# A change to a kernel

A Trainium2 kernel in raw Bass. Each change is traced through the code before it is run; then its result is given, and at the end why.

## The inputs

From the reference program:

~~~python
D_MODEL = 1024
BATCH = 1
SEQ = 256
DEPTH = 2
N_MIXERS = 2
N_A_LAYERS = (DEPTH + 1) // 2
N_B_LAYERS = DEPTH // 2
Q_BLOCK = 128
SB_HEADS = 16
SB_HEAD_DIM = D_MODEL // SB_HEADS
DSA_HEADS = 16
DSA_LATENT = 128
DSA_V_DIM = D_MODEL // DSA_HEADS
IDX_HEADS = 8
IDX_DIM = 64
TOPK_MAX = 256
DSA_IN = DSA_HEADS * DSA_LATENT + DSA_LATENT + IDX_HEADS * IDX_DIM + IDX_DIM + IDX_HEADS
NUM_BUCKETS = 32
MAX_DISTANCE = 128
FFN_DIM = 2816
CONV_W = 3
RMS_EPS = 1e-6
NEG = -1e30
DEPTH_2 = 1
MIX_WIDTH = D_MODEL
ATTN_HEAD_DIM = 64
ATTN_WIDTH = MIX_WIDTH // 2
ATTN_HEADS = ATTN_WIDTH // ATTN_HEAD_DIM
ATTN_KV_HEADS = ATTN_HEADS // 4
ATTN_KV_WIDTH = ATTN_KV_HEADS * ATTN_HEAD_DIM
WINDOW = 128
ATTN_BLOCK = 128
HGRN_KEY_DIM = 128
HGRN_WIDTH = MIX_WIDTH - ATTN_WIDTH
HGRN_HEADS = HGRN_WIDTH // HGRN_KEY_DIM
HGRN_VAL_DIM = HGRN_WIDTH // HGRN_HEADS
HGRN_KEY_WIDTH = HGRN_HEADS * HGRN_KEY_DIM
CHUNK = 64
IN_COLS = sum(IN_SPLITS)
CONV_WIDTH = 3
N_MOD = 6
EPS = 1e-6
def setup_inputs(seed=0):
    out = dict(first_inputs(seed))
    for name, value in second_inputs(seed + 1).items():
        if name != "x":
            out[name + "_2"] = value
    return out
def setup_inputs(seed=0):
    import zlib
    import numpy as np
    out = dict(_drawn_inputs(seed))
    spreads = {}
    factors = {'ada_b': 3.166,
     'norm_mix': 2.838,
     'dsa_q_norm': 8.0,
     'dsa_k_norm': 8.0,
     'ffn_conv_b': 8.0,
     'mix_norm_g_2': 4.412,
     'b_in_2': 4.715,
     'attn_sinks_2': 64.0,
     'attn_out_g_2': 27.07,
     'hgrn_lb_logits_2': 8.0,
     'hgrn_out_g_2': 8.0,
     'ffn_norm_g_2': 3.934,
     'conv_b_2': 22.126}
    for name, (base, spread) in spreads.items():
        noise = np.random.default_rng([zlib.crc32(name.encode()), seed]).standard_normal(out[name].shape)
        drawn = base * np.exp(spread * noise) if base else spread * noise
        out[name] = __import__('jax').numpy.asarray(drawn.astype(out[name].dtype))
    for name, factor in factors.items():
        out[name] = (out[name] * factor).astype(out[name].dtype)
    return out
~~~

## The kernel

This version passes the check below. Parts that the changes do not touch are left out, as marked.

~~~python
from contextlib import ExitStack
import numpy as np
import concourse.bass as bass
from concourse import mybir
F32 = mybir.dt.float32
BF16 = mybir.dt.bfloat16
I32 = mybir.dt.int32
ACT = mybir.ActivationFunctionType
ALU = mybir.AluOpType
AXX = mybir.AxisListType.X
T = 256
D = 1024
P = 128
KC = D // P
SLAB = 256
NSLOT = 6
NMOD = 6
# ... lines 18 to 23 stand in the diff
IH, ID = 8, 64
# ... lines 25 to 30 left out
HH = 4
# ... lines 32 to 46 left out
    def next(self, k=1):
        self.n += k
        return self.value()
    def value(self, ago=0):
        return self.by * (self.n - ago)
# ... lines 52 to 58 left out
def build(nc, A, out):
    es = ExitStack()
    with es:
        def sb(name, shape, dt=F32):
            return es.enter_context(nc.sbuf_tensor(name, shape, dt))
        sems = {}
        def sem(name, by=1):
            s = es.enter_context(nc.semaphore(name))
            sems[name] = (s, by)
            return s
        slot = [sb(f"slot{s}", [P, KC, SLAB]) for s in range(NSLOT)]
        ada_slot = [sb(f"ada_slot{k}", [P, D]) for k in range(KC)]
# ... lines 71 to 77 stand in the diff
        mod = sb("mod", [P, NMOD * KC])
        gain = sb("gain", [P, 2 * KC])
# ... lines 80 to 84 left out
        ident = sb("ident", [P, P])
# ... lines 86 to 91 stand in the diff
        qT = sb("qT", [P, 2, T])
        kT = sb("kT", [P, 2, T])
        vtok = sb("vtok", [P, 2, T])
        att_work = sb("att_work", [P, 8, 384])
# ... lines 96 to 104 left out
        fm = sb("fm", [P, 6, T])
# ... lines 106 to 119 left out
        kb = sb("kb", [P, 2])
# ... lines 121 to 127 stand in the diff
        fm_flat = fm.rearrange("p c t -> p (c t)")
        score, cross = fm_flat[:, 0:D], fm_flat[:, D:D + HH * P]
        lb = sb("lb", [P, HH])
        omlb = sb("omlb", [P, HH])
        same_b = sb("same_b", [P, 6, P], BF16)
        cg, cv, sg = ffn_work[:, 0, :, :], ffn_work[:, 1, :, :], ffn_work[:, 2, :, :]
# ... lines 134 to 136 left out
        PS = es.enter_context(nc.psum_tensor("PS", [P, 8, 512], F32))
        unit_full = [sem(f"unit_full{u}") for u in range(4)]
        unit_read = [sem(f"unit_read{u}") for u in range(4)]
        slot_loaded = [sem(f"slot_loaded{s}", 16) for s in range(NSLOT)]
        slot_used = [sem(f"slot_used{s}") for s in range(NSLOT)]
        ada_loaded = [sem(f"ada_loaded{k}", 16) for k in range(KC)]
        ada_used = [sem(f"ada_used{k}") for k in range(KC)]
        c_loaded = sem("c_loaded", 16)
        params_loaded = sem("params_loaded", 16)
        x_loaded = sem("x_loaded", 16)
# ... lines 147 to 152 stand in the diff
        mod_ready = sem("mod_ready")
# ... lines 154 to 178 left out
        lb_diff = sem("lb_diff")
# ... lines 180 to 195 left out
        ada_b, norm_mix, norm_ffn = A["ada_b"], A["norm_mix"], A["norm_ffn"]
# ... lines 197 to 231 left out
        def col(name, c=0, n=1):
            return pcol[:, place[name] + c:place[name] + c + n]
# ... lines 234 to 250 left out
        FIRST, AFTER_OUT, AFTER_FFN = (KC,), (2, 2, 2, 2), (4, 2, 2)
        block = es.enter_context(nc.Block())
        @block.sync
        def _(sp):
# ... lines 255 to 262 left out
            def load_ada(l, n, ks=range(KC)):
                for k in ks:
                    c = bk(f"ada_used{k}")
                    if c.n:
                        sp.wait_ge(ada_used[k], c.value())
                    c.next()
                    sp.dma_start(ada_slot[k][:, :], ada_w[l][k * P:(k + 1) * P, bass.ds(n * D, D)])\
                        .then_inc(ada_loaded[k], 16)
# ... lines 271 to 274 left out
            def load_ffn_step(l, i, g):
                slot_free(g)
                load(g, slot[g][:, :, :], kslab(w_up[l])[:, :, bass.ds(i * SLAB, SLAB)])
                slot_free(g + 1)
                load(g + 1, slot[g + 1][:, :, :], kslab(w_up[l])[:, :, bass.ds(i * SLAB + FF, SLAB)])
                slot_free(g + 2)
                load(g + 2, slot[g + 2].rearrange("p k n -> p (k n)").rearrange("p (r n) -> p r n", r=2),
# ... lines 282 to 294 stand in the diff
            def load_qkv(i, which=range(3)):
                for s in which:
# ... lines 297 to 367 left out
        def _(pool):
            def step(ins):
                step.n += 1
                ins.then_inc(pool_step, 1)
                pool.wait_ge(pool_step, step.n)
            step.n = 0
            step(pool.memset(ident[:, :], 0.0))
            step(pool.affine_select(out=ident[:, :], in_=ident[:, :], compare_op=ALU.not_equal, fill=1.0,
# ... lines 376 to 381 stand in the diff
                                    base=0, pattern=[[-1, P]], channel_multiplier=1))
            step(pool.memset(strict_b[:, :], 0.0))
            pool.affine_select(out=strict_b[:, :], in_=strict_b[:, :], compare_op=ALU.is_gt, fill=NEG,
                               base=0, pattern=[[1, P]], channel_multiplier=-1).then_inc(consts_ready, 1)
            step(pool.memset(flip[:, :], 0.0))
            step(pool.affine_select(out=flip[:, :], in_=flip[:, :], compare_op=ALU.not_equal, fill=1.0,
                                    base=1 - P, pattern=[[1, P]], channel_multiplier=1))
# ... lines 389 to 420 left out
        def _(pe):
            bk = Book(sems)
            mm = pe.matmul
            def fill(u):
                c = bk(f"unit_full{u}")
                if c.n:
                    pe.wait_ge(unit_read[u], c.value())
                return c.next()
            def arrived(s, k=1):
# ... lines 430 to 452 stand in the diff
                for k in range(KC):
                    if by_chunk:
                        pe.wait_ge(h_ready, bk("h_ready").next())
                    last = mm(PS[:, bank, half * T:half * T + T], slot[s][:, k, m * P:(m + 1) * P], x[:, k, :],
                              start=k == 0, stop=k == KC - 1)
# ... lines 458 to 463 stand in the diff
                        last = mm(PS[:, 2 * OUT_UNITS[l][n] + m, 0:T], slot[OUT_SLOTS[l][n]][:, k, m * P:(m + 1) * P],
                                  oT[:, k, :], start=k == 0, stop=k == KC - 1)
                        if frees is not None:
                            last.then_inc(slot_used[frees], 1)
                            frees = None
                return last
            def out_start(l, n, chunks, frees=None):
# ... lines 471 to 477 stand in the diff
                        arrived(OUT_SLOTS[l][n])
# ... lines 479 to 484 stand in the diff
                    fill(2 + j_odd)
                    last = project(4 + 2 * j_odd, g, j_odd, hT, first_frees=gate_frees, by_chunk=by_chunk)
                    if j_odd:
                        last.then_inc(slot_used[g], 1)
                    project(5 + 2 * j_odd, g + 1, j_odd, hT).then_inc(unit_full[2 + j_odd], 1)
                def down(j_odd, g, start=False, stop=False, first_frees=None):
# ... lines 491 to 495 left out
                    for c in range(KC):
                        last = mm(PS[:, c // 2, (c % 2) * T:(c % 2) * T + T],
                                  w[:, j_odd * D + c * P:j_odd * D + (c + 1) * P], act[:, j_odd, :],
# ... lines 499 to 526 stand in the diff
            fill(0)
# ... lines 528 to 540 left out
            for t in range(2):
# ... lines 542 to 555 stand in the diff
                fill(1)
                project(2, 1, 0, hT, first_frees=frees)
                project(3, 1, 1, hT).then_inc(unit_full[1], 1)
            def sb_value():
                arrived(2)
                fill(1)
                for tt in range(2):
                    for k in range(KC):
                        last = mm(PS[:, 2 + tt, 0:SLAB], hT[:, k, tt * P:(tt + 1) * P], slot[2][:, k, :],
                                  start=k == 0, stop=k == KC - 1)
                        if tt == 0 and k == 0:
                            last.then_inc(slot_used[1], 1)
                last.then_inc(unit_full[1], 1)
            def sb_scores(first):
                if first:
                    was_read(0)
                for m in range(2):
                    fill(2 + m)
                    for lo_t, hi_t, lo_k in ((0, T, 0), (T, T + P, P)):
                        for e in range(2):
                            b, lo = 4 + 2 * m + e, 64 * e
                            last = mm(PS[:, b, lo_t:hi_t], kT[lo:lo + 64, m, lo_k:lo_k + P], qT[lo:lo + 64, m, lo_k:T],
# ... lines 578 to 586 left out
            def sb_suffix(frees):
                for m in range(2):
                    fill(2 + m)
                    for e in range(2):
# ... lines 591 to 597 left out
                        last = mm(PS[:, b, T:T + P], neg_tri[:, :], esp[:, h, T:T + P], start=False, stop=True,
                                  skip_group_check=True)
                    last.then_inc(unit_full[2 + m], 1)
            def sb_mix():
                fill(0)
                for m in range(2):
                    was_read(2 + m)
                    for lo_p, hi_p, lo_t, tt in ((0, T, 0, 0), (T, T + P, P, 1)):
                        for e in range(2):
                            h, lo = 2 * m + e, 64 * e
# ... lines 608 to 614 stand in the diff
                sb_scores(i == 0)
                if i < 3:
                    sb_query()
                else:
                    pe.wait_ge(small_loaded, 16 * N_SMALL_DMAS)
                    fill(0)
                    for t in range(2, NROW):
                        n = tile_rows[t]
                        pe.transpose(PS[:, (t - 2) // 4, (t - 2) % 4 * P:(t - 2) % 4 * P + n], prow[0:n, t, :],
# ... lines 624 to 630 stand in the diff
                sb_mix()
# ... lines 632 to 644 stand in the diff
            project(1, 3, 1, hT).then_inc(unit_full[0], 1)
# ... lines 646 to 648 left out
            project(3, 4, 1, hT).then_inc(unit_full[1], 1)
            arrived(5, 2)
            fill(2)
            project(4, 5, 0, hT, first_frees=4)
            project(5, 5, 1, hT).then_inc(unit_full[2], 1)
            fill(3)
            for tt in range(2):
                for k in range(KC):
                    last = mm(PS[:, 6, tt * IH:(tt + 1) * IH], hT[:, k, tt * P:(tt + 1) * P], wi_w[:, k, :],
                              start=k == 0, stop=k == KC - 1)
                    if tt == 0 and k == 0:
                        last.then_inc(slot_used[5], 1)
# ... lines 661 to 733 left out
            was_read(1)
            out_start(1, 0, KC - 1)
# ... lines 736 to 746 stand in the diff
                arrived(s)
                fill(u)
                project(2 * u, s, 0, hT, first_frees=frees)
                project(2 * u + 1, s, 1, hT).then_inc(unit_full[u], 1)
# ... lines 751 to 828 left out
            pair(5, 0, 4)
            pair(0, 1, 5)
            pair(1, 0, 0)
            window_keys(1)
            was_read(0)
            was_read(1)
            window_scores(0, 2)
            pair(3, 0, None)
# ... lines 837 to 876 left out
            out_start(2, 1, 4)
# ... lines 878 to 885 stand in the diff
                tt = u - 2
                for c in range(KC):
                    if u == 2:
                        pe.wait_ge(scaled_ready, 6 * KC + c + 1)
# ... lines 890 to 893 left out
        def _(act_e):
            bk = Book(sems)
            def full(u):
                act_e.wait_ge(unit_full[u], bk(f"unit_full{u}").next())
            def skip(u, k=1):
                bk(f"unit_full{u}").next(k)
            def link(ins):
                ins.then_inc(act_step, 1)
                act_e.wait_ge(act_step, bk("act_step").next())
            def root(dst, ps):
# ... lines 904 to 930 stand in the diff
                    act_e.activation(sg[:, odd, :], cg[:, odd, :], ACT.Silu).then_inc(silu_ready, 1)
                skip(0)
# ... lines 933 to 938 stand in the diff
                    for odd in (0, 1, 0, 1):
                        chunk(odd)
# ... lines 941 to 945 left out
            for u in (1, 2):
                full(u)
                act_e.activation(xT[:, 4 * u - 4:4 * u, :].rearrange("p (b i) t -> p b (i t)", b=2),
# ... lines 949 to 955 stand in the diff
            sb_query()
            skip(1, 2)
            for i in range(4):
# ... lines 959 to 964 left out
                for m in range(2):
                    buf = esp[:, 2 * m:2 * m + 2, :]
                    act_e.activation(buf, buf, ACT.Ln, bias=1.0).then_inc(e_ready[m], 1)
                if i < 3:
# ... lines 969 to 975 stand in the diff
                        .then_inc(unit_read[2 + m], 1)
# ... lines 977 to 988 stand in the diff
            full(2)
            act_e.activation(fm[:, 4:6, :], PS[:, 4:6, 0:T], ACT.Copy).then_inc(unit_read[2], 1)
# ... lines 991 to 1032 left out
            for _ in range(3):
# ... lines 1034 to 1036 left out
                read_q(1)
# ... lines 1038 to 1050 stand in the diff
                    c = place["b_in"] + name_at // P + 2 * i + m
                    last = act_e.activation(dst[:, (2 * i + m) * T:(2 * i + m + 1) * T], PS[:, 2 * u + m, 0:T], func,
                                            bias=pcol[:, c:c + 1])
# ... lines 1054 to 1123 left out
            act_e.activation(sq_flat[:, 0:D].rearrange("p (b n) -> p b n", b=2), PS[:, 2:4, :], ACT.Square,
                             scale=P ** -0.5)
# ... lines 1126 to 1132 stand in the diff
        def _(dve):
            bk = Book(sems)
            def full(u):
                dve.wait_ge(unit_full[u], bk(f"unit_full{u}").next())
            def skip(u, k=1):
                bk(f"unit_full{u}").next(k)
            def link(ins):
                ins.then_inc(dve_step, 1)
                dve.wait_ge(dve_step, bk("dve_step").next())
            def ada(l, n, ks):
                cbase = KC if l == 2 else 0
                dst = ada_acc[:, bass.ds(n * D, D)]
                for k in ks:
                    dve.wait_ge(ada_loaded[k], bk(f"ada_loaded{k}").next())
                    c = cond[:, cbase + k:cbase + k + 1]
                    if k == 0:
                        ins = dve.tensor_scalar(dst, ada_slot[k][:, :], c, None, ALU.mult)
                    else:
                        dve.wait_ge(ada_used[k - 1], bk(f"ada_used{k - 1}").value())
# ... lines 1152 to 1180 stand in the diff
                    for m in range(2):
                        c = 2 * n + m
                        ins = dve.scalar_tensor_tensor(xT[:, c, :], PS[:, 2 * u + m, 0:T],
# ... lines 1184 to 1194 stand in the diff
                    if both and c.n:
                        dve.wait_ge(act_ready[odd], c.value())
                    for dst, ps, off in parts:
                        dve.tensor_scalar(dst, ps[:, 0:T], dcol(f"conv2_{l}", j + off), dcol(f"convb_{l}", j + off),
                                          ALU.mult, ALU.add).then_inc(dve_step, 1)
                        st.next()
                    for n, (dst, ps, off) in enumerate(parts):
                        dve.wait_ge(dve_step, st.value(len(parts) - 1))
                        dve.scalar_tensor_tensor(dst[:, 1:T], ps[:, 0:T - 1], dcol(f"conv1_{l}", j + off), dst[:, 1:T],
                                                 ALU.mult, ALU.add).then_inc(dve_step, 1)
                        st.next()
                    for n, (dst, ps, off) in enumerate(parts):
                        dve.wait_ge(dve_step, st.value(len(parts) - 1 - n))
# ... lines 1208 to 1220 stand in the diff
                        bk(f"act_ready{odd}").next()
                        dve.wait_ge(unit_read[2 + odd], bk(f"unit_full{2 + odd}").value())
                        dve.tensor_tensor(act[:, odd, :], sg[:, odd, :], cv[:, odd, :], ALU.mult).then_inc(act_ready[odd], 1)
# ... lines 1224 to 1246 stand in the diff
                    if c == 3:
# ... lines 1248 to 1258 left out
            for t in range(2):
                n = tile_rows[t]
# ... lines 1261 to 1268 stand in the diff
                dve.tensor_copy(kT[:, :, :], PS[:, 2:4, 0:T]).then_inc(unit_read[1], 1)
# ... lines 1270 to 1275 left out
            for i in range(4):
# ... lines 1277 to 1287 left out
                else:
                    full(0)
                    dve.tensor_copy(rel_cols[:, :], PS[0:H, 1, 384:384 + NBUCKET]).then_inc(rel_cols_ready, 1)
                    for t in range(2, NROW):
                        n = tile_rows[t]
# ... lines 1293 to 1299 stand in the diff
                full(0)
                dst = oT_flat[:, i * (2 * T):(i + 1) * (2 * T)].rearrange("p (c t) -> p c t", c=2)
                dve.tensor_scalar(dst, PS[:, 0:2, 0:T], 1.0, None, ALU.mult).then_inc(unit_read[0], 1)
# ... lines 1303 to 1315 stand in the diff
            full(1)
            dve.tensor_copy(fm[:, 2:4, :], PS[:, 2:4, 0:T]).then_inc(unit_read[1], 1)
# ... lines 1318 to 1326 left out
            for pair in range(IH // 2):
# ... lines 1328 to 1330 left out
                for e in range(2):
                    h = 2 * pair + e
                    for tt, (lo, hi) in enumerate(((0, P), (P, 384))):
# ... lines 1334 to 1336 left out
                        else:
                            dve.wait_ge(dve_step, st.value(1))
                            ins = dve.scalar_tensor_tensor(acc, r, w, acc, ALU.mult, ALU.add)
# ... lines 1340 to 1402 left out
            for i in range(3):
# ... lines 1404 to 1409 left out
                logits(1, i + 1)
# ... lines 1411 to 1422 stand in the diff
            b_at = place["b_in"]
            segs = ((0, P), (P, 384))
            def diff(n):
# ... lines 1426 to 1428 left out
                if size == P:
                    b, e = (x.rearrange("p (h t) -> p h t", h=HH) for x in (hb, decay[0]))
                    ins = dve.tensor_tensor(e[:, :, 0:P], b[:, :, 0:P], b[:, :, P - 1:P].to_broadcast([P, HH, P]),
                                            ALU.subtract)
                else:
                    b, e = (x.rearrange("p (n w) -> p n w", w=2 * size) for x in (hb, decay[n % 3]))
                    ins = dve.tensor_tensor(e, b, b[:, :, size - 1:size].to_broadcast([P, D // (2 * size), 2 * size]),
# ... lines 1436 to 1549 left out
            for c in range(4):
                ins = dve.scalar_tensor_tensor(oT[:, c, :], oT[:, c, :], col("attn_out_g", c), rstd[:, :],
# ... lines 1552 to 1559 left out
            for h in range(HH):
                ins = dve.scalar_tensor_tensor(oT[:, 4 + h, :], oT[:, 4 + h, :], col("hgrn_out_g", h),
                                               sq_flat[:, D + h * T:D + (h + 1) * T], ALU.mult, ALU.mult)
# ... lines 1563 to 1569 stand in the diff
                full(u)
# ... lines 1571 to 1593 left out
~~~

## The check

Each version is built for the chip and then run in the instruction-level simulator with its race detector on. The run must end, and the outputs must be finite and agree with the reference within bounds. A version can fail by a data race, a semaphore race, a deadlock, NaN or inf, wrong values, a read of memory that it has not written, or a refusal by the build. The simulator fills memory that was never written with NaN and refuses most reads of bytes that still belong to an earlier tile.

## Change 1, to the kernel above

~~~diff
--- before.py
+++ after.py
@@ -18,6 +18,9 @@
 FF = 2816
 FJ = FF // P
 FSTEPS = FF // SLAB
+XW = T + 4
+MOD_STEPS = {5: 0, 8: 2}
+ADA_STEPS = [[divmod(n, KC) for n in range(5 * s, min(5 * s + 5, NMOD * KC))] for s in range(10)]
 OUT_SLOTS = ((3, 4, 5, 2), (3, 4, 5, 2), (2, 3, 4, 5))
 OUT_UNITS = ((0, 1, 0, 1), (0, 1, 0, 1), (0, 3, 1, 2))
 H, DL = 16, 128
@@ -71,7 +74,8 @@
         xT = sb("xT", [P, KC, T])
         hT = sb("hT", [P, KC, T])
         oT = sb("oT", [P, KC, T])
-        sq = sb("sq", [P, KC, T])
+        xg = sb("xg", [P, KC, XW])
+        sq = xg.rearrange("p c t -> p (c t)")[:, 0:KC * T].rearrange("p (c t) -> p c t", c=KC)
         k_sq = sb("k_sq", [P, T])
         rstd = sb("rstd", [P, T])
         ada_acc = sb("ada_acc", [P, NMOD * D])
@@ -86,6 +90,9 @@
         ident_b = sb("ident_b", [P, P], BF16)
         eps_col = sb("eps_col", [P, 1])
         ones = sb("ones", [P, P])
+        lane = sb("lane", [P, 32])
+        msum = sb("msum", [P, 2 * KC])
+        cc = sb("cc", [P, 4])
         neg_ones = sb("neg_ones", [P, P])
         neg_tri = sb("neg_tri", [P, P])
         strict_b = sb("strict_b", [P, P], BF16)
@@ -121,7 +128,10 @@
         vi_bias = sb("vi_bias", [P, P + HH * P])
         sink_e = sb("sink_e", [P, 2, 2, 2])
         hq, hf, hg, hgi, hk, hb = (ada_acc[:, n * D:(n + 1) * D] for n in range(6))
-        sq_flat = sq.rearrange("p c t -> p (c t)")
+        sq_flat = xg.rearrange("p c t -> p (c t)")
+        raw = fm[:, 0:4, :].rearrange("p (o m) t -> p o m t", o=2)
+        mod_tmp = fm[:, 4:6, :].rearrange("p v (c j) -> p v c j", j=32)
+        mod_tmp_2 = att_work.rearrange("p h n -> p (h n)")[:, 2560:3072].rearrange("p (v c j) -> p v c j", v=2, j=32)
         bias0_flat = bias0.rearrange("p h n -> p (h n)")
         decay = (hf, bias0_flat[:, 0:D], bias0_flat[:, D:2 * D])
         decayed = ada_slot
@@ -147,6 +157,13 @@
         pool_step = sem("pool_step")
         consts_ready = sem("consts_ready")
         sq_ready = sem("sq_ready")
+        xg_ready = sem("xg_ready")
+        stat_full = sem("stat_full")
+        rstd_ready = sem("rstd_ready")
+        gain_ready = sem("gain_ready")
+        mods_full = sem("mods_full")
+        mods_read = sem("mods_read")
+        down_part = sem("down_part")
         x_part_ready = sem("x_part_ready")
         scaled_ready = sem("scaled_ready")
         h_ready = sem("h_ready")
@@ -282,13 +299,11 @@
                      w_down[l][bass.ds(i * SLAB, SLAB), :].rearrange("(r p) n -> p r n", p=P))
             def load_ffn(l):
                 load_ffn_step(l, 0, 0)
-                if l < 2:
-                    load_ada(l + 1, 0)
-                for i in range(5):
-                    for half in range(2):
-                        load_ffn_step(l, i * 2 + 1 + half, 3 - 3 * half)
-                        if l < 2:
-                            load_ada(l + 1, i + 1, range(4 * half, 4 * half + 4))
+                for n in range(10):
+                    load_ffn_step(l, n + 1, 3 - 3 * (n % 2))
+                    if l < 2:
+                        for v, k in ADA_STEPS[n]:
+                            load_ada(l + 1, v, (k,))
             def load_rows(group, loaded):
                 for t, row, n, rows_of in group:
                     sp.dma_start(prow[row:row + n, t, :], rows_of).then_inc(loaded, 16)
@@ -376,6 +391,10 @@
                                     base=0, pattern=[[-1, P]], channel_multiplier=1))
             step(pool.tensor_copy(ident_b[:, :], ident[:, :]))
             step(pool.memset(ones[:, :], 1.0))
+            step(pool.memset(lane[:, :], 0.0))
+            for n in range(4):
+                step(pool.affine_select(out=lane[:, :], in_=lane[:, :], compare_op=ALU.not_equal, fill=1.0,
+                                        base=-32 * n, pattern=[[-1, 32]], channel_multiplier=1))
             step(pool.memset(eps_col[:, :], EPS))
             step(pool.memset(neg_ones[:, :], -1.0))
             step(pool.affine_select(out=neg_tri[:, :], in_=neg_ones[:, :], compare_op=ALU.is_ge, fill=0.0,
@@ -430,23 +449,26 @@
                 pe.wait_ge(slot_loaded[s], bk(f"slot_loaded{s}").next(k))
             def was_read(u, ago=0):
                 pe.wait_ge(unit_read[u], bk(f"unit_full{u}").value(ago))
-            def mods(l, first, count, free_slot=None, u=3):
-                fill(u)
-                pe.wait_ge(ada_used[KC - 1], bk(f"ada_used{KC - 1}").next(count))
-                for v in range(first * KC, (first + count) * KC):
-                    last = mm(PS[:, 2 * u, v:v + 1], ada_acc[:, v * P:(v + 1) * P], ones[:, 0:1], start=True, stop=True)
-                    if v == 0 and free_slot is not None:
-                        last.then_inc(slot_used[free_slot], 1)
-                last.then_inc(unit_full[u], 1)
-            def norm(parts, free_slot=None):
-                fill(2)
+            def mods(v, u):
+                c = bk("mods_full")
+                if c.n:
+                    pe.wait_ge(mods_read, c.value())
+                c.next()
+                pe.wait_ge(ada_used[KC - 1], bk(f"ada_used{KC - 1}").next(2))
+                for i in range(2):
+                    acc = ada_acc[:, (v + i) * D:(v + i + 1) * D].rearrange("p (c j) -> p c j", c=KC)
+                    for n in range(4):
+                        last = mm(PS[32 * n:32 * n + 32, 2 * u + i, T:2 * T], ones[:, 0:32], acc[:, :, 32 * n:32 * n + 32],
+                                  start=True, stop=True, skip_group_check=True)
+                last.then_inc(mods_full, 1)
+            def norm(parts, bank=4, free_slot=None):
                 for c in range(KC):
                     if c in np.cumsum((0,) + parts):
                         pe.wait_ge(sq_ready, bk("sq_ready").next())
-                    last = mm(PS[:, 4, 0:T], ones[:, :], sq[:, c, :], start=c == 0, stop=c == KC - 1)
+                    last = mm(PS[:, bank, 0:T], ones[:, :], hT[:, c, :], start=c == 0, stop=c == KC - 1)
                     if c == 0 and free_slot is not None:
                         last.then_inc(slot_used[free_slot], 1)
-                last.then_inc(unit_full[2], 1)
+                last.then_inc(stat_full, 1)
             def h_wait():
                 pe.wait_ge(h_ready, bk("h_ready").next(KC))
             def project(bank, s, m, x, first_frees=None, half=0, by_chunk=False):
@@ -458,6 +480,15 @@
                     if k == 0 and first_frees is not None:
                         last.then_inc(slot_used[first_frees], 1)
                 return last
+            def project_raw(bank, s, m, first_frees=None, by_chunk=False):
+                for k in range(KC):
+                    if by_chunk:
+                        pe.wait_ge(xg_ready, bk("xg_ready").next())
+                    last = mm(PS[:, bank, 0:T + 1], slot[s][:, k, m * P:(m + 1) * P], xg[:, k, 0:T + 1],
+                              start=k == 0, stop=k == KC - 1)
+                    if k == 0 and first_frees is not None:
+                        last.then_inc(slot_used[first_frees], 1)
+                return last
             def out_products(l, n, chunks, frees=None):
                 for m in range(2):
                     for k in chunks:
@@ -471,7 +502,7 @@
                 arrived(OUT_SLOTS[l][n])
                 fill(OUT_UNITS[l][n])
                 out_products(l, n, range(chunks), frees=frees)
-            def out_projection(l, started=()):
+            def out_projection(l, started=(), after_first=None):
                 for n in range(len(OUT_SLOTS[l])):
                     done = started[n] if n < len(started) else 0
                     if not done:
@@ -479,6 +510,8 @@
                         fill(OUT_UNITS[l][n])
                     out_products(l, n, range(done, KC), frees=OUT_SLOTS[l][n - 1] if n else None)\
                         .then_inc(unit_full[OUT_UNITS[l][n]], 1)
+                    if n == 0 and after_first is not None:
+                        after_first()
             def ffn(l):
                 a_cnt = [bk("act_ready0"), bk("act_ready1")]
                 def up(j_odd, g, gate_frees=None, by_chunk=False):
@@ -499,28 +532,41 @@
                                   start=start and c % 2 == 0, stop=stop, skip_group_check=True)
                         if c == 0 and first_frees is not None:
                             last.then_inc(slot_used[first_frees], 1)
+                        if c in (1, 5) and stop:
+                            last.then_inc(down_part, 1)
                         if c == 3 and stop:
                             last.then_inc(unit_full[0], 1)
                     return last
-                def step(g, old):
+                def step(g, old, first=False):
                     arrived(g)
                     arrived(g + 1)
-                    up(0, g)
+                    up(0, g, by_chunk=first)
                     down(1, old).then_inc(act_used[1], 1)
                     up(1, g, gate_frees=old + 2)
                     arrived(g + 2)
                     down(0, g, first_frees=g + 1).then_inc(act_used[0], 1)
+                def up_raw(j_odd):
+                    fill(2 + j_odd)
+                    last = project_raw(4 + 2 * j_odd, 0, j_odd, by_chunk=not j_odd)
+                    if j_odd:
+                        last.then_inc(slot_used[0], 1)
+                    else:
+                        was_read(0)
+                        norm(AFTER_OUT, bank=0, free_slot=OUT_SLOTS[l][-1])
+                    project_raw(5 + 2 * j_odd, 1, j_odd).then_inc(unit_full[2 + j_odd], 1)
                 arrived(0)
                 arrived(1)
-                up(0, 0, by_chunk=True)
-                up(1, 0)
+                up_raw(0)
+                up_raw(1)
                 arrived(2)
                 fill(0)
                 fill(1)
                 down(0, 0, start=True, first_frees=1).then_inc(act_used[0], 1)
-                for _ in range(5):
-                    step(3, 0)
-                    step(0, 3)
+                for n in range(10):
+                    if l < 2 and n in MOD_STEPS:
+                        was_read(2)
+                        mods(MOD_STEPS[n], 2)
+                    step(3 - 3 * (n % 2), 3 * (n % 2), first=n == 0)
                 down(1, 0, stop=True).then_inc(unit_full[1], 1)
             pe.wait_ge(consts_ready, 1)
             pe.wait_ge(c_loaded, 16 * len(C_ROWS))
@@ -542,14 +588,13 @@
                 n = tile_rows[t]
                 last = pe.transpose(PS[:, 0, t * P:t * P + n], prow[0:n, t, :], ident[0:n, 0:n])
             last.then_inc(unit_full[0], 1)
+            was_read(2)
             norm(FIRST)
-            mods(0, 1, 1)
-            mods(0, 0, 1)
-            h_wait()
-            def sb_query():
+            mods(0, 3)
+            def sb_query(by_chunk=False):
                 arrived(0)
                 fill(0)
-                project(0, 0, 0, hT)
+                project(0, 0, 0, hT, by_chunk=by_chunk)
                 project(1, 0, 1, hT).then_inc(unit_full[0], 1)
             def sb_key(frees=None):
                 arrived(1)
@@ -608,7 +653,7 @@
                             last = mm(PS[lo:lo + 64, m, lo_t:T], vtok[:, tt, h * 64:h * 64 + 64], prob[:, h, lo_p:hi_p],
                                       start=tt == 0, stop=tt == 1, skip_group_check=True)
                 last.then_inc(unit_full[0], 1)
-            sb_query()
+            sb_query(by_chunk=True)
             sb_key(frees=0)
             sb_value()
             for i in range(4):
@@ -624,7 +669,8 @@
                                      ident[0:n, 0:n])
                     pe.transpose(PS[0:H, 1, 384:384 + NBUCKET], rel_rows[:, :], ident[0:NBUCKET, 0:NBUCKET])\
                         .then_inc(unit_full[0], 1)
-                    mods(0, 2, 3, u=1)
+                    was_read(1)
+                    mods(2, 1)
                 sb_suffix(0 if i < 3 else None)
                 if i < 3:
                     sb_key()
@@ -632,13 +678,13 @@
                 if i < 3:
                     sb_value()
             was_read(0)
-            out_projection(0)
-            norm(AFTER_OUT, free_slot=OUT_SLOTS[0][-1])
-            mods(0, 5, 1)
+            was_read(3)
+            out_projection(0, after_first=lambda: mods(4, 3))
             ffn(0)
-            mods(1, 0, 3, free_slot=2)
-            norm(AFTER_FFN)
-            mods(1, 3, 3)
+            was_read(2)
+            norm(AFTER_FFN, free_slot=2)
+            was_read(3)
+            mods(4, 3)
             arrived(3)
             fill(0)
             project(0, 3, 0, hT, by_chunk=True)
@@ -736,11 +782,11 @@
             mix(1)
             was_read(1)
             out_projection(1, started=(KC - 1,))
-            norm(AFTER_OUT, free_slot=OUT_SLOTS[1][-1])
             ffn(1)
-            mods(2, 0, 3, free_slot=2)
-            norm(AFTER_FFN)
-            mods(2, 3, 3)
+            was_read(2)
+            norm(AFTER_FFN, free_slot=2)
+            was_read(3)
+            mods(4, 3)
             h_wait()
             pe.wait_ge(band_ready, 1)
             def pair(s, u, frees):
@@ -878,8 +924,8 @@
             out_start(2, 2, 4)
             pe.wait_ge(mixed_ready, 1)
             out_projection(2, started=(4, 4, 4))
-            norm(AFTER_OUT, free_slot=OUT_SLOTS[2][-1])
             ffn(2)
+            was_read(2)
             norm(AFTER_FFN)
             for u in (2, 3):
                 fill(u)
@@ -904,27 +950,41 @@
                 full(2)
                 link(act_e.activation(dst, ps, ACT.Ln, bias=eps_col[:, :]))
                 act_e.activation(dst, dst, ACT.Exp, scale=-0.5).then_inc(unit_read[2], 1)
-            def norm(shift, parts, units=OUT_UNITS[0]):
+            def norm_root(bank):
+                act_e.wait_ge(stat_full, bk("stat_full").next())
+                link(act_e.activation(rstd[:, :], PS[:, bank, 0:T], ACT.Ln, bias=eps_col[:, :]))
+                act_e.activation(rstd[:, :], rstd[:, :], ACT.Exp, scale=-0.5).then_inc(rstd_ready, 1)
+            def shifted(shift):
+                for c in range(KC):
+                    act_e.wait_ge(scaled_ready, bk("scaled_ready").next())
+                    act_e.activation(hT[:, c, :], hT[:, c, :], ACT.Identity, bias=mod[:, shift * KC + c:shift * KC + c + 1])\
+                        .then_inc(h_ready, 1)
+            def squares(c, k):
+                act_e.activation(hT[:, c:c + k, :], xT[:, c:c + k, :], ACT.Square, scale=D ** -0.5).then_inc(sq_ready, 1)
+            def norm_raw(units):
+                act_e.wait_ge(gain_ready, bk("gain_ready").next())
+                for n in range(4):
+                    skip(units[n])
+                    act_e.wait_ge(unit_read[units[n]], bk(f"unit_full{units[n]}").value())
+                    for c in (2 * n, 2 * n + 1):
+                        act_e.activation(xg[:, c, 0:T], xT[:, c, :], ACT.Copy, scale=gain[:, KC + c:KC + c + 1])\
+                            .then_inc(xg_ready, 1)
+                    squares(2 * n, 2)
+                norm_root(0)
+            def norm(shift, parts):
                 c = 0
                 for n, k in enumerate(parts):
                     if parts == FIRST:
                         act_e.wait_ge(unit_read[2], bk("unit_full2").value())
-                    elif parts == AFTER_OUT:
-                        skip(units[n])
-                        act_e.wait_ge(unit_read[units[n]], bk(f"unit_full{units[n]}").value())
                     elif n == 1:
                         act_e.wait_ge(x_part_ready, bk("x_part_ready").next())
                     else:
                         act_e.wait_ge(unit_read[n // 2], bk(f"unit_full{n // 2}").value())
-                    act_e.activation(sq[:, c:c + k, :], xT[:, c:c + k, :], ACT.Square, scale=D ** -0.5).then_inc(sq_ready, 1)
+                    squares(c, k)
                     c += k
-                root(rstd[:, :], PS[:, 4, 0:T])
-                if shift is None:
-                    return
-                for c in range(KC):
-                    act_e.wait_ge(scaled_ready, bk("scaled_ready").next())
-                    act_e.activation(hT[:, c, :], hT[:, c, :], ACT.Identity, bias=mod[:, shift * KC + c:shift * KC + c + 1])\
-                        .then_inc(h_ready, 1)
+                norm_root(4)
+                if shift is not None:
+                    shifted(shift)
             def ffn(l):
                 def chunk(odd):
                     act_e.wait_ge(conv_ready, bk("conv_ready").next())
@@ -933,6 +993,7 @@
                 skip(1)
                 chunk(0)
                 skip(2)
+                shifted(3)
                 chunk(1)
                 skip(3)
                 for _ in range(5):
@@ -949,7 +1010,6 @@
                                  PS[:, 2 * u:2 * u + 2, :], ACT.Copy).then_inc(unit_read[u], 1)
             skip(0)
             norm(0, FIRST)
-            skip(3, 2)
             def sb_query():
                 full(0)
                 act_e.activation(qT[:, :, :], PS[:, 0:2, 0:T], ACT.Copy, scale=0.125).then_inc(unit_read[0], 1)
@@ -969,7 +1029,6 @@
                     sb_query()
                 else:
                     skip(0)
-                    skip(1)
                 for m in range(2):
                     full(2 + m)
                     act_e.activation(prob[:, 2 * m:2 * m + 2, :], PS[:, 4 + 2 * m:6 + 2 * m, 0:384], ACT.Exp)\
@@ -977,12 +1036,9 @@
                 skip(0)
                 if i < 3:
                     skip(1, 2)
-            norm(3, AFTER_OUT)
-            skip(3)
+            norm_raw(OUT_UNITS[0])
             ffn(0)
-            skip(3)
             norm(0, AFTER_FFN)
-            skip(3)
             full(0)
             act_e.activation(fm[:, 0:2, :], PS[:, 0:2, 0:T], ACT.Copy).then_inc(unit_read[0], 1)
             skip(1)
@@ -1038,13 +1094,11 @@
                 read_p(0)
                 softmax(1)
             read_p(1)
-            norm(3, AFTER_OUT)
+            norm_raw(OUT_UNITS[1])
             ffn(1)
-            skip(3)
             act_e.wait_ge(lb_diff, 1)
             act_e.activation(lb[:, :], lb[:, :], ACT.Sigmoid).then_inc(lb_ready, 1)
             norm(0, AFTER_FFN)
-            skip(3)
             def gate(dst, name_at, u, func, i):
                 full(u)
                 for m in range(2):
@@ -1126,7 +1180,7 @@
             act_e.activation(oT_flat[:, D:2 * D].rearrange("p (b n) -> p b n", b=2), PS[:, 2:4, :], ACT.Copy)\
                 .then_inc(unit_read[1], 1)
             root(sq_flat[:, D:2 * D].rearrange("p (b n) -> p b n", b=2), PS[:, 4:6, :])
-            norm(3, AFTER_OUT, units=OUT_UNITS[2])
+            norm_raw(OUT_UNITS[2])
             ffn(2)
             norm(None, AFTER_FFN)
         @block.vector
@@ -1152,29 +1206,38 @@
                         ins = dve.scalar_tensor_tensor(dst, ada_slot[k][:, :], c, dst, ALU.mult, ALU.add)
                     bk(f"ada_used{k}").next()
                     ins.then_inc(ada_used[k], 1)
-            def mods(l, first, count, u=3):
-                full(u)
-                lo, n = first * KC, count * KC
-                if l:
-                    dve.wait_ge(unit_read[1], bk("unit_full1").value())
-                dve.tensor_tensor(mod[:, lo:lo + n], PS[:, 2 * u, lo:lo + n], col(f"ada_b{l}", lo, n), ALU.add)\
-                    .then_inc(unit_read[u], 1)
-                dve.wait_ge(unit_read[u], bk(f"unit_full{u}").value())
-                for which, vec, g in ((0, 1, f"norm_mix{l}"), (1, 4, f"norm_ffn{l}")):
-                    if first <= vec < first + count:
-                        link(dve.scalar_tensor_tensor(gain[:, which * KC:(which + 1) * KC],
-                                                      mod[:, vec * KC:(vec + 1) * KC], 1.0, col(g, 0, KC),
-                                                      ALU.add, ALU.mult))
+            def mods(l, v, u, mod_tmp=mod_tmp):
+                dve.wait_ge(mods_full, bk("mods_full").next())
+                ps = PS[:, 2 * u:2 * u + 2, T:2 * T].rearrange("p v (c j) -> p v c j", j=32)
+                ins = dve.tensor_tensor(mod_tmp, ps, lane[:, :].unsqueeze(1).unsqueeze(1).to_broadcast([P, 2, KC, 32]), ALU.mult)
+                ins.then_inc(mods_read, 1)
+                dve.wait_ge(mods_read, bk("mods_full").value())
+                link(dve.tensor_reduce(msum[:, :], mod_tmp.rearrange("p v c j -> p (v c) j"), AXX, ALU.add))
+                ins = dve.tensor_tensor(mod[:, v * KC:(v + 2) * KC], msum[:, :], col(f"ada_b{l}", v * KC, 2 * KC), ALU.add)
+                for which, vec, at, g in ((0, 1, 0, f"norm_mix{l}"), (1, 4, 4, f"norm_ffn{l}")):
+                    if v == at:
+                        link(ins)
+                        ins = dve.scalar_tensor_tensor(gain[:, which * KC:(which + 1) * KC], mod[:, vec * KC:(vec + 1) * KC],
+                                                       1.0, col(g, 0, KC), ALU.add, ALU.mult)
+                        if which:
+                            ins.then_inc(gain_ready, 1)
+                            dve.wait_ge(gain_ready, bk("gain_ready").next())
+                            return
+                link(ins)
             def root():
                 skip(2)
                 dve.wait_ge(unit_read[2], bk("unit_full2").value())
-            def norm(which):
-                root()
-                for c in range(KC):
+            def norm(which, chunks=range(KC)):
+                if len(chunks) == KC:
+                    dve.wait_ge(rstd_ready, bk("rstd_ready").next())
+                for c in chunks:
                     g = col("final", c) if which is None else gain[:, which * KC + c:which * KC + c + 1]
                     dve.scalar_tensor_tensor(hT[:, c, :], xT[:, c, :], g, rstd[:, :], ALU.mult, ALU.mult)\
                         .then_inc(scaled_ready, 1)
-            def out_projection(gate, units=OUT_UNITS[0]):
+            def shift_column(shift):
+                link(dve.tensor_copy(xg[:, :, T:T + 1], mod[:, shift * KC:(shift + 1) * KC].unsqueeze(2)))
+            def out_projection(gate, units=OUT_UNITS[0], after_first=None):
+                shift_column(3)
                 for n in range(4):
                     u = units[n]
                     full(u)
@@ -1184,11 +1247,26 @@
                                                        mod[:, gate * KC + c:gate * KC + c + 1], xT[:, c, :],
                                                        ALU.mult, ALU.add)
                     ins.then_inc(unit_read[u], 1)
+                    if n == 0 and after_first is not None:
+                        after_first()
             def ffn(l):
                 both = l < 2
-                def chunk(j, odd):
+                def normalise(odd):
                     full(2 + odd)
-                    g_ps, v_ps = PS[:, 4 + 2 * odd, :], PS[:, 5 + 2 * odd, :]
+                    if not odd:
+                        dve.wait_ge(rstd_ready, bk("rstd_ready").next())
+                    for m in range(2):
+                        dve.tensor_tensor(raw[:, odd, m, :], PS[:, 4 + 2 * odd + m, 0:T], rstd[:, :], ALU.mult)
+                    ins = dve.tensor_copy(cc[:, 2 * odd:2 * odd + 2], PS[:, 4 + 2 * odd:6 + 2 * odd, T:T + 1].rearrange("p m o -> p (m o)"))
+                    link(ins)
+                    for m in range(2 if both else 1):
+                        ins = dve.tensor_scalar(raw[:, odd, m, :], raw[:, odd, m, :], cc[:, 2 * odd + m:2 * odd + m + 1],
+                                                None, ALU.add)
+                    link(ins)
+                def chunk(j, odd, g_ps=None, v_ps=None):
+                    if g_ps is None:
+                        full(2 + odd)
+                        g_ps, v_ps = PS[:, 4 + 2 * odd, :], PS[:, 5 + 2 * odd, :]
                     parts = ((cg[:, odd, :], g_ps, 0), (cv[:, odd, :], v_ps, FJ))[:2 if both else 1]
                     st = bk("dve_step")
                     c = bk(f"act_ready{odd}")
@@ -1208,13 +1286,16 @@
                         ins = dve.scalar_tensor_tensor(dst[:, 2:T], ps[:, 0:T - 2], dcol(f"conv0_{l}", j + off),
                                                        dst[:, 2:T], ALU.mult, ALU.add)
                         ins.then_inc(conv_ready if n == 0 else unit_read[2 + odd], 1)
-                def product(odd):
+                def product(odd, normalised=False):
                     dve.wait_ge(silu_ready, bk("silu_ready").next())
                     c = bk(f"act_used{odd}")
                     if c.n:
                         dve.wait_ge(act_used[odd], c.value())
                     c.next()
-                    if not both:
+                    if normalised and not both:
+                        dve.scalar_tensor_tensor(act[:, odd, :], raw[:, odd, 1, :], cc[:, 2 * odd + 1:2 * odd + 2],
+                                                 sg[:, odd, :], ALU.add, ALU.mult).then_inc(unit_read[2 + odd], 1)
+                    elif not both:
                         dve.tensor_tensor(act[:, odd, :], sg[:, odd, :], PS[:, 5 + 2 * odd, 0:T], ALU.mult)\
                             .then_inc(unit_read[2 + odd], 1)
                     else:
@@ -1224,23 +1305,30 @@
                 skip(0)
                 skip(1)
                 for odd in range(2):
-                    chunk(odd, odd)
-                    if both:
-                        ada(l + 1, 0, range(4 * odd, 4 * odd + 1))
-                    product(odd)
-                    if both:
-                        ada(l + 1, 0, range(4 * odd + 1, 4 * odd + 4))
-                for i in range(5):
-                    for jj in range(4):
-                        chunk(i * 4 + 2 + jj, jj % 2)
-                        if both:
-                            ada(l + 1, i + 1, range(2 * jj, 2 * jj + 1))
-                        product(jj % 2)
-                        if both:
-                            ada(l + 1, i + 1, range(2 * jj + 1, 2 * jj + 2))
+                    normalise(odd)
+                    chunk(odd, odd, raw[:, odd, 0, :], raw[:, odd, 1, :])
+                    if odd == 0:
+                        norm(1, range(0, 2))
+                    product(odd, normalised=True)
+                    if odd == 0:
+                        norm(1, range(2, KC))
+                for n in range(10):
+                    steps = ADA_STEPS[n] if both else []
+                    for odd in range(2):
+                        chunk(2 * n + 2 + odd, odd)
+                        mine = steps[2 * odd:2 * odd + 2 + odd]
+                        for v, k in mine[:1]:
+                            ada(l + 1, v, (k,))
+                        product(odd)
+                        for v, k in mine[1:]:
+                            ada(l + 1, v, (k,))
+                        if both and odd == 0 and n in MOD_STEPS:
+                            mods(l + 1, MOD_STEPS[n], 2)
                 bk("act_used1").n -= 1
                 for c in range(KC):
                     if c % 4 == 0:
+                        dve.wait_ge(down_part, bk("down_part").next())
+                    elif c % 4 == 2:
                         dve.wait_ge(unit_full[c // 4], bk(f"unit_full{c // 4}").value())
                     ins = dve.scalar_tensor_tensor(xT[:, c, :], PS[:, c // 2, (c % 2) * T:(c % 2) * T + T],
                                                    mod[:, 5 * KC + c:5 * KC + c + 1], xT[:, c, :], ALU.mult, ALU.add)
@@ -1261,8 +1349,7 @@
                 ins = dve.tensor_copy(pcol[:, t * P:t * P + n], PS[:, 0, t * P:t * P + n])
             ins.then_inc(unit_read[0], 1)
             ada(0, 0, range(KC))
-            mods(0, 1, 1)
-            mods(0, 0, 1)
+            mods(0, 0, 3)
             norm(0)
             def sb_key():
                 full(1)
@@ -1293,7 +1380,7 @@
                         ins = dve.tensor_copy(pcol[:, t * P:t * P + n],
                                               PS[:, (t - 2) // 4, (t - 2) % 4 * P:(t - 2) % 4 * P + n])
                     ins.then_inc(unit_read[0], 1)
-                    mods(0, 2, 3, u=1)
+                    mods(0, 2, 1)
                 ada(0, i + 2, range(0, 5))
                 if i < 3:
                     sb_key()
@@ -1303,13 +1390,10 @@
                 ada(0, i + 2, range(5, KC))
                 if i < 3:
                     sb_value()
-            out_projection(2)
-            norm(1)
-            mods(0, 5, 1)
+            out_projection(2, after_first=lambda: mods(0, 4, 3))
             ffn(0)
-            mods(1, 0, 3)
             norm(0)
-            mods(1, 3, 3)
+            mods(1, 4, 3, mod_tmp_2)
             link(dve.scalar_tensor_tensor(gqk[:, :], col("dsa_q_norm"), float(DL) ** -0.5, col("dsa_k_norm"),
                                           ALU.mult, ALU.mult))
             skip(0)
@@ -1411,12 +1495,10 @@
                 probabilities(1, i + 1)
             read_o(1, 3)
             out_projection(2)
-            norm(1)
+            dve.tensor_tensor(lb[:, :], col("lb0", 0, HH), col("lb1", 0, HH), ALU.subtract).then_inc(lb_diff, 1)
             ffn(1)
-            mods(2, 0, 3)
-            dve.tensor_tensor(lb[:, :], col("lb0", 0, HH), col("lb1", 0, HH), ALU.subtract).then_inc(lb_diff, 1)
             norm(0)
-            mods(2, 3, 3)
+            mods(2, 4, 3, mod_tmp_2)
             dve.wait_ge(lb_ready, 1)
             link(dve.tensor_scalar(omlb[:, :], lb[:, :], -1.0, 1.0, ALU.mult, ALU.add))
             hi_t = hgi.rearrange("p (t n) -> p t n", t=2)
@@ -1563,7 +1645,6 @@
             link(ins)
             dve.tensor_tensor(oT_flat[:, D:2 * D], oT_flat[:, D:2 * D], hg, ALU.mult).then_inc(mixed_ready, 1)
             out_projection(2, units=OUT_UNITS[2])
-            norm(1)
             ffn(2)
             norm(None)
             for u in (2, 3):
~~~

### Trace

1. The hunks, in order.
 - Constants: XW=260, MOD_STEPS {5:0, 8:2}, ADA_STEPS (10 groups of 5, 48 items).
 - Buffers: xg [P,8,260]; sq becomes the first 2048 floats of xg's row; lane, msum and cc are new. raw = fm chunks 0..3, mod_tmp = fm chunks 4..5, mod_tmp_2 = att_work floats 2560..3071.
 - Semaphores: xg_ready, stat_full, rstd_ready, gain_ready, mods_full, mods_read, down_part.
 - SP: ada loads are spread by ADA_STEPS. Pool: lane is built.
 - PE: mods writes banks 2u, 2u+1, columns T:2T; norm reads hT and writes bank 4 or 0; project_raw has N=257; ffn is reordered.
 - ACT: norm_raw, shifted, norm_root. DVE: mods, normalise, norm split in two, ffn order, the lb_diff move.

2. ADA_STEPS. Step s holds n=5s..5s+4: s=0 gives (0,0)..(0,4), s=9 gives 45,46,47. DVE takes steps[0:2] for odd 0 and steps[2:5] for odd 1, so all five are used, and all three in step 9. SP and DVE follow the same (v,k) order. PE's mods waits on ada_used[7] advanced by 2 per call, while vectors v, v+1 finish at n=8v+15: v=0 at n=15, in step 3; v=2 at n=31, in step 6; v=4 at n=47, step 9. Does PE at step 5 wait on something DVE issues later? No: DVE finished v=0,1 in step 3, and v=2,3 in step 6, before step 8. DVE's mods at n=5 follows product(0) of step 5, while PE's mods precedes PE's step 5. The counts agree.

3. mods banks. matmul(out, lhsT=ones[:,0:32], rhs=acc[:,:,32n:32n+32]) has M=32, N=8*32=256, output partitions 32n..32n+31, columns 256..511. It lands at column tile 32n, which is legal. Masking with lane (1 where p mod 32 = j) and summing over j gives partition p of chunk c the value acc[c*128+32n+j], which is right. The lane affine_select has base -32n, pattern -1, channel 1: p-32n-j = 0 fills 1. That is right. lane precedes consts_ready on Pool; DVE reaches it through mods_full, which follows PE's wait on consts_ready, provided consts_ready is raised after lane; strict_b, which raises it, stands later with step waits between.

4. start=True clears has_written over the whole bank on that quadrant. Which groups are open there? In ffn mods(…,2) writes banks 4,5 with banks 0-3 holding down's accumulation, so those are untouched. Banks 4,5 hold up groups; `was_read(2)` precedes. The next up(0) does fill(2) and writes columns 0:T of banks 4,5 while DVE may be reading columns T:2T of the same banks. Is that a bank conflict? In step 5 PE issues mods, then up(0,g): fill(2) waits only for unit_read[2], already met. DVE's read of mods comes after chunk(odd 0) and product(0) of n=5, hence after full(2) of that up(0), which PE raised at its end. The next PE write to banks 4,5 is up(0) of step 6, whose fill(2) needs unit_read[2] from step 5's odd 0, raised by chunk's value part when both, before DVE's mods read on the same engine. So PE may start up(0) of step 6 while DVE reads the mods columns of banks 4,5.

5. Does something else order those two? In step 5 PE goes up(0), down(1,old), up(1), down(0); step 6 then begins with up(0). down(0) of step 5 waits act_ready[0], which DVE's product(0) raises, just before mods on DVE. down has 8 output chunks over 2 k, then arrived waits on slot loads follow. up(0) of step 6 then fills only on unit_read[2]. DVE's mods read is one tensor_tensor after the product, plus `ada` items issued between (steps[1:2], mine[1:]): product(0), ada, mods. So nothing but time separates the read (after act_ready[0]) from PE's step 6 up(0). Is a wait present that covers it? step's body: arrived(g), arrived(g+1) for step 6 wait on slot_loaded of the loads, which need slot_used, not DVE. The other waits: fill(2), fill(3) and act_ready. down(1,old) in step 6 needs act_ready[1] of step 5's product(1), which is after mods, but it follows up(0).

6. Is there a transitive path through SP loads? load_ffn_step(l,n+1,…) sits behind `load_ada`, which waits ada_used[k], set by DVE. The loads for PE's step(6), group g=3, are load_ffn_step(l,7,3-3*(6%2)=3): for n=6, 3-0=3. SP issues those in order after ADA_STEPS[5] = n 25..29 = (3,1)..(3,5). load_ada(v=3,k=1) waits ada_used[1] at its previous use, v=2, k=1, which is item 17, in step 3. The 8-deep ada slots mean item n waits on item n-8: items 25..29 wait on items 17..21, step 3 and 4. Those precede step 5 on DVE. So the SP path gives no order later than DVE's step 4.

7. Slot order: load of step 6's slabs into slots 3,4,5 waits slot_used, from PE only. So the PE write to bank 4 columns 0:T in step 6 is unordered with DVE's read of bank 4 columns T:2T. The suspicion must still account for both=True, where unit_read[2] is raised by the `n == 1` part of chunk: `ins.then_inc(conv_ready if n == 0 else unit_read[2 + odd], 1)`; l<2 when mods is called, so both is True and the increment precedes mods.

8. Does DVE's queue close it? Could the unit_read[2] that up(0) in step 6 awaits be a later one? PE fill sequence: up(0) of step n needs c.value(), c.n being the unit_full2 count so far, namely through step n-1's up(0). Step 6 thus needs step 5's read, as in step 4 here. The printed up() has its middle shown: `fill(2 + j_odd)`, project(4+2j), project(5+2j). PE has no mods_read wait except inside its mods, next at n=8: `pe.wait_ge(mods_read, c.value())`, too late for steps 6 and 7.

9. Are the accesses disjoint in bytes? Yes, columns 0:255 versus 256:511. The Trainium skill's PSUM page states that TensorE writing while VectorE reads one bank × quadrant collides even on disjoint columns. So it is a PSUM bank conflict if the detector treats it by bank. down(0) in step 5 does wait for act_ready[0]: does a matmul stretch intervene? It has 16 matmuls of N=256, about 16*109 ns warm at the bf16 rate, or 1.7 us; DVE meanwhile does one ada item of 1024 fp32 (about 1.2 us) and then the 512-element read (about 0.7 us). ADA_STEPS[5] has mine = steps[0:2], with one item after product. The read falls roughly at 1.2–1.9 us, against PE's up(0) at about 1.7 us at that rate. Order rests on timing only.

10. Other mods sites. mods(0,2,1) in i=3: PE writes banks 2,3 columns T:2T after was_read(1). Next on units 1: out_projection's fill(1) needs the unit_full1 count; DVE reads the mods result early in i=3, before later oT reads, and was_read(0) orders PE after them. out_projection's after_first: mods(4,3) writes banks 6,7, after was_read(3); DVE reads before finishing n=1. PE's up_raw(1) does fill(3) and writes banks 6,7; before it, was_read(0) in up_raw(0) with units (0,1,0,1) waits for DVE's n=2 read, after after_first. That one is closed. mods(1,4,3) after norm in ffn's end: DVE runs it after norm(0); PE's next writer of bank 6 is fill(3) for the index product, reached after project by_chunk on h_ready; h_ready comes from norm(0), issued before mods. Layer 1's project(4..5) waits unit 2's read by other engines only, so bank 6 column 0:16 versus DVE's read is a second place ordered by little, though slot loads intervene.

11. norm/hT: norm_raw's squares write hT while previous hT readers on PE were done by out_projection. rstd is written by ACT after stat_full. shifted(3) waits scaled_ready chunk by chunk; DVE norm(1) writes hT after rstd_ready, which follows the PE statistics read. Math: raw times rstd plus shift column T·W equals the normalised projection. raw lives in fm, mod_tmp in fm 4..5, disjoint. Closed.

12. Column T of xg: shift_column(3) writes xg[:, :, 256] before out_projection reads on DVE; unit_read transitively orders it ahead of PE. sq_flat spans overlap it, but in layer 2 sq_flat uses precede out_projection on DVE, and ACT's root write is read by DVE first. Closed.

13. The first fault met is expected at layer 0's ffn, step 5 to 6: DVE's masked multiply reading banks 4,5 against PE's next up(0). The count of waits leaves them unordered on every schedule. The forecast is a data race through a bank conflict, with the doubt that the detector may judge by bytes and that the timing may separate the two.

Verdict before the run: it fails with a data race (chance of passing: 37 in 100).

### Result

The version failed with a data race.

~~~text
PsumBankConflict: PSUM bank conflict (core 0): PE WRITE(PS) and the earlier DVE READ(PS) both use PSUM bank 4, partitions 0-31, and nothing orders them: the earlier instruction is DVE instruction #249 and engine PE is only synchronized with DVE instructions through #247.
Prior Instruction I-5580 : DVE TensorTensor wait:S[mods_full]>=4 out=[dt.float32@fm_set+1024:[[1536, 128], [1, 512]]] in=[dt.float32@PS_set+2304:[[4096, 128], [512, 2], [1, 256]], dt.float32@lane_set:[[32, 128], [0, 2], [0, 8], [1, 32]]] op=AluOpType.mult  update:S[mods_read]++1
Current Instruction I-1778 :  PE Matmult wait:S[unit_read2]>=16 out=[dt.float32@PS_set+2048:[[4096, 128], [1, 256]]] in=[dt.float32@hT_set:[[2048, 128], [1, 256]], dt.float32@slot3_set:[[2048, 128], [1, 128]]] start_tensor_calc=True stop_tensor_calc=False tile_size=(128, 128) tile_position=(0, 0) 
~~~

## Trying a fix

Steps 4 to 9 found it: DVE #249, waiting for mods_full>=4, is layer 0's step-5 masked read of banks 4 and 5; PE's slot3 product into bank 4 is step 6's. PE gets a wait for mods_read there, after step 8, and after both layer-end mods(4, 3) calls (step 10).

~~~diff
--- before.py
+++ after.py
@@ -567,4 +567,6 @@
                         was_read(2)
                         mods(MOD_STEPS[n], 2)
+                    elif l < 2 and n - 1 in MOD_STEPS:
+                        pe.wait_ge(mods_read, bk("mods_full").value())
                     step(3 - 3 * (n % 2), 3 * (n % 2), first=n == 0)
                 down(1, 0, stop=True).then_inc(unit_full[1], 1)
@@ -699,4 +701,5 @@
             project(5, 5, 1, hT).then_inc(unit_full[2], 1)
             fill(3)
+            pe.wait_ge(mods_read, bk("mods_full").value())
             for tt in range(2):
                 for k in range(KC):
@@ -789,4 +792,5 @@
             mods(4, 3)
             h_wait()
+            pe.wait_ge(mods_read, bk("mods_full").value())
             pe.wait_ge(band_ready, 1)
             def pair(s, u, frees):
~~~

Each new wait counts the PE's own mods calls, so it passes only after the DVE's read of that result. The DVE reaches the read in step n from products and activations already issued before step n + 1, and the SP loads it needs come earlier, so no cycle appears. The layer-end reads need only mods_full. The remaining risk is a second fault that the first hid, in left-out uses of fm, att_work or the unit counts. Chance of passing: 77 in 100.

The patched version passed the check.

The pass confirms that PE's missing wait for `mods_read` before `up(0)` of step 6 was the fault; the patched version was not run on a chip. The patch cures it and keeps the change. It gives up the overlap of DVE's masked read with PE's next step in the `ffn`, and with the work behind the two layer-end waits. The try's "need only `mods_full`" leaves out DVE's `norm(0)`, which stands before that `mods` and waits for `rstd_ready`; PE issues its own `norm` before the new waits, so that wait closes no cycle. The waits before step 9, before the index product's `mm` and after layer 2's `h_wait()` were not tested alone; for layer 2's the following products are left out.

## Why change 1 failed

The Trainium skill's PSUM page gives the rule: a TensorE write and a VectorE read of one bank and quadrant collide even at disjoint columns. Before the change `mods` took a unit with `fill(u)` and DVE raised `unit_read[u]` after its read, so the next fill of that unit was held. On a chip, if the two overlapped in time, that page gives a `PSUM_COLLISION` error and mostly wrong data for the reader (not run).

The trace in hindsight. The forecast was right, decided by steps 4 to 8. Step 5, "8 output chunks over 2 k", and step 9, "It has 16 matmuls of N=256", are false: `down` issues one matmul per c, so 8, about 0.87 us at the trace's 109 ns. Its 1.7 us is about double that; ordering was never affected. Step 1's "10 groups of 5" is loose: the last group holds 3, as step 2 says. Step 10, "waits unit 2's read by other engines only", is false: that read is raised by DVE in `ffn(0)`'s `chunk`, merely earlier than `mods`. Its second place, bank 6 in layer 1, rests partly on left-out lines and was not reported; the patched version puts a wait for `mods_read` after that `fill(3)`, before the product. The result settles step 13's doubt: for this PE write and DVE read in PSUM the checker judges by bank and quadrant, not bytes.

To carry over. When a PSUM result moves into spare columns of a bank with its own semaphore, check that the next TensorE write to that bank and quadrant is ordered after the reader of those columns, by a wait of its own or through other waits; the old unit's semaphore alone does not show it when it is raised before that read.
